# A change to a kernel

A Trainium2 kernel in raw Bass. Each change is traced through the code before it is run; then its result is given, and at the end why.

## The inputs

From the reference program:

~~~python
D_MODEL = 2048
BATCH = 1
SEQ = 256
DEPTH = 1
HEAD_DIM = 128
N_HEADS_A = 8
N_HEADS_B = 8
D_A = N_HEADS_A * HEAD_DIM
D_B = N_HEADS_B * HEAD_DIM
D_MIX = D_A + D_B
IDX_HEADS = 16
IDX_DIM = 64
DSA_TOPK_MAX = 256
MOBA_BLOCK = 256
MOBA_TOPK_MAX = 3
DSA_Q_CHUNK = 64
MOBA_Q_CHUNK = 16
RMS_EPS = 1e-6
NEG_INF = -1e30
COL_WIDTHS = [D_A, D_A, D_A, D_A,
              IDX_HEADS * IDX_DIM, IDX_DIM, IDX_HEADS,
              D_B, D_B, D_B, D_B]
D_IN = sum(COL_WIDTHS)
COL_SPLITS = [int(s) for s in np.cumsum(COL_WIDTHS)[:-1]]
D_MIX_2 = D_MODEL
RWKV_HEAD = 64
RWKV_WIDTH = D_MIX_2 // 2
RWKV_HEADS = RWKV_WIDTH // RWKV_HEAD
DECAY_LORA = 64
AAA_LORA = 64
GATE_LORA = 160
GN_EPS = 64e-5
QK_NOPE = 128
QK_ROPE = 64
V_HEAD = 128
MLA_WIDTH = D_MIX_2 - RWKV_WIDTH
MLA_HEADS = MLA_WIDTH // V_HEAD
Q_LORA = 512
KV_LORA = 512
ROPE_THETA = 10000.0
Q_BLOCK = 128
D_FF = 5632
CONV_W = 3
NORM_EPS = 1e-6
NEG_INF_2 = -1e30
D_IN_2 = sum(IN_SPLITS)
def setup_inputs(seed=0):
    out = dict(first_inputs(seed))
    for name, value in second_inputs(seed + 1).items():
        if name != "x":
            out[name + "_2"] = value
    return out
def setup_inputs(seed=0):
    import zlib
    import numpy as np
    out = dict(_drawn_inputs(seed))
    spreads = {}
    factors = {'b_ada': 5.589,
     'g_norm': 4.218,
     'q_norm_a': 8.0,
     'k_norm_a': 8.0,
     'k_norm_idx': 5.782,
     'q_norm_b': 8.0,
     'k_norm_b': 8.0,
     'rwkv_w2_2': 64.0,
     'rwkv_k_k_2': 27.481,
     'rwkv_gn_w_2': 16.184,
     'rwkv_gn_b_2': 45.61,
     'mla_q_norm_g_2': 8.0,
     'mla_kv_norm_g_2': 5.574,
     'ffn_conv_b_2': 27.61,
     'rwkv_k_a_2': 5.085,
     'rwkv_r_k_2': 3.729,
     'ffn_norm_g_2': 7.636}
    for name, (base, spread) in spreads.items():
        noise = np.random.default_rng([zlib.crc32(name.encode()), seed]).standard_normal(out[name].shape)
        drawn = base * np.exp(spread * noise) if base else spread * noise
        out[name] = jnp.asarray(drawn.astype(out[name].dtype))
    for name, factor in factors.items():
        out[name] = (out[name] * factor).astype(out[name].dtype)
    return out
~~~

## The kernel

This version passes the check below. Parts that the changes do not touch are left out, as marked.

~~~python
from contextlib import ExitStack
import numpy as np
import concourse.bass as bass
from concourse import mybir
F32 = mybir.dt.float32
F32R = mybir.dt.float32r
I32 = mybir.dt.int32
ALU = mybir.AluOpType
ACT = mybir.ActivationFunctionType
AX_X = mybir.AxisListType.X
ds = bass.ds
P = 128
# ... lines 13 to 34 left out
C = 64
NCH = L // C
# ... lines 37 to 73 left out
    def wait(self):
        self.eng.wait_ge(self.sem, self.value())
# ... lines 76 to 90 left out
    def wait(self, eng, name, step):
        eng.wait_ge(self.sem, step * len(self.names) + (self.names.index(name) + 1))
def build(nc, a, out):
    ctx = ExitStack()
    with ctx:
# ... lines 96 to 248 left out
        end_s = small[:, 264:296].rearrange("p (f c) -> p f c", c=NCH)
        mid_s = small[:, 296:328].rearrange("p (f c) -> p f c", c=NCH)
        fac = small[:, 328:360].rearrange("p (f c) -> p f c", c=NCH)
# ... lines 252 to 275 left out
        act_took, dve_took = sem("act_took"), sem("dve_took")
# ... lines 277 to 289 left out
        ki_var, ki_rstd, kix_ready, kixT_ready, kb_ready = map(sem, ["ki_var", "ki_rstd", "kix_ready", "kixT_ready", "kb_ready"])
# ... lines 291 to 321 left out
        pe_state, act_state, dve_state = sem("pe_state"), sem("act_state"), sem("dve_state")
# ... lines 323 to 586 left out
        def _(pool):
# ... lines 588 to 674 left out
            P_, S_ = Steps(pe_step, pe_names), Steps(pe_state, pe_state_names)
# ... lines 676 to 681 left out
            for c in range(NCH):
# ... lines 683 to 712 left out
        def _(pe):
# ... lines 714 to 730 left out
            def tok_chunk(n, pair, width, more=0, begin=lambda kk: None, rot=0, hx=HX):
                for q in range(PIECES):
                    wh, wl = view(WH, nth(n + q) % 2, width), view(WL, (n + q) % NSLOT, width)
                    for k in range(PK):
                        kk = q * PK + k
                        begin(kk)
# ... lines 737 to 742 left out
            def feat_chunk(n, pair, width, more=0, begin=lambda kk: None, pk=PK):
                for q in range(KT // pk):
                    wh, wl = view(WH, nth(n + q) % 2, width, pk), view(WL, (n + q) % NSLOT, width, pk)
                    for k in range(pk):
                        kk = q * pk + k
                        begin(kk)
# ... lines 749 to 755 left out
            def wide_chunk(n, first, width, more=0, begin=lambda kk: None, hx=HX):
                for q in range(PIECES):
                    wh, wl = view(WH, nth(n + q) % 2, width), view(WL, (n + q) % NSLOT, width)
                    for k in range(PK):
                        kk = q * PK + k
                        begin(kk)
# ... lines 762 to 793 left out
            def piece(n, q, token, first, width):
                if token:
                    i = (n - n_in) % IN_PIECES
                    if q == 3 and i == 3:
                        pe.wait_ge(act_took, 4)
# ... lines 799 to 832 left out
            def taken(ht, *turn):
                def begin(kk):
                    if kk % 2 == 0:
                        if turn and kk // 2 + 2 < 8:
                            turn[0](kk // 2 + 2)
                        pe.wait_ge(ht_ready, ht + kk // 2 + 1)
                return begin
            pe.wait_ge(consts_set, 1)
            pe.wait_ge(c_in, 16)
            pe.transpose(BANK[7][:, 0:KT], c_rows[0:KT, :], ident[0:KT, 0:KT]).then_inc(cT_ready, 1)
            pe.wait_ge(c_wide, 1)
            for n in range(4):
                mod_piece(n)
            def turn_in(g):
                pe.wait_ge(xn_ready, 2)
                if g >= 2:
                    pe.wait_ge(xT_taken, 2 * (g - 1))
                for f in range(2):
                    for t in range(TT):
                        last = pe.transpose(BANK[4 + g % 2][:, f * L + t * P:f * L + (t + 1) * P],
                                            XN[t][:, (2 * g + f) * P:(2 * g + f + 1) * P], ident[:])
                last.then_inc(xT_ready, 1)
            for n in range(4, 8):
                turn_in(2 * (n - 4))
                turn_in(2 * (n - 4) + 1)
                if n == 7:
                    pe.wait_ge(params_in, PARAM_DMAS * 16)
                    for g, r in enumerate(GROUP_ROWS):
                        last = pe.transpose(BANK[6][:, g * P:g * P + r], rows[0:r, g, :], ident[0:r, 0:r])
                    last.then_inc(colsT_ready, 1)
                mod_piece(n)
            for q in range(4):
                more = 8 * (q + 1)
                mod_cols(q)
                for i, (token, first, width) in enumerate(((False, 1, P), (True, 2, CH), (False, 4, CH), (True, 2, CH), (False, 6, CH))):
                    if q < 3:
                        for n in range(*((0, 3), (3, 4), (4, 5), (5, 6), (6, 8))[i]):
                            mod_piece(more + n)
                    piece(n_in + IN_PIECES * q + i, q, token, first, width)
                    if q == 3 and i == 1:
                        pe.wait_ge(kiT_taken, 1)
                        for t in range(TT):
                            last = pe.transpose(BANK[0][:, t * P:t * P + P], KIT[:, t * P:(t + 1) * P], ident[:])
                        last.then_inc(ki_ready, 1)
            pe.wait_ge(act_took, 6)
            pe.wait_ge(kix_ready, 4)
            for lo in range(2):
                for t in range(TT):
                    last = pe.transpose(BANK[4][:, lo * L + t * P:lo * L + (t + 1) * P], KIX[:, t, lo, :], ident[:])
            last.then_inc(kixT_ready, 1)
            def index_step(s):
                j, t = s // 2, s % 2
                w = (t + 1) * P
                if s == 0:
                    pe.wait_ge(headT_taken, 6)
                if s >= 2:
                    pe.wait_ge(relu_ready, s - 1)
                pe.matmul(BANK[4 + t][:, 0:2 * w].rearrange("p (a n) -> p a n", a=2), QI[:, j, t * P:(t + 1) * P], KB[:, :, 0:w],
                          start=True, stop=True).then_inc(idx_ready, 1)
            def index_from(s):
                def begin(kk):
                    if kk % 2 == 1:
                        index_step(s + kk // 2)
                return begin
            def turn_heads(b, c):
                pe.wait_ge(head_normed, b * 4 + c + 1)
                for g in range(2):
                    for f in range(2):
                        for t in range(TT):
                            h = 2 * g + f
# ... lines 903 to 926 stand in the diff
            def turn_y(g):
                if g < 4:
                    pe.wait_ge(out_taken, 4 * (g + 1))
                    if g:
                        pe.wait_ge(ht_ready, 8 + g)
                else:
                    if g == 4:
                        pe.wait_ge(out_taken, 4 * HEADS)
                    pe.wait_ge(ht_ready, 8 + g - 1)
                for f in range(2):
                    for t in range(TT):
                        last = pe.transpose(y_bank(g)[:, f * L + t * P:f * L + (t + 1) * P],
                                            Z1[:, g // 4, t, (2 * (g % 4) + f) * P:(2 * (g % 4) + f + 1) * P], ident[:])
                last.then_inc(xT_ready, 1)
            def gate_piece(h):
                ada_piece(n_gate + h, h, BANK[0])
                if h in Y_TURNS:
                    turn_y(Y_TURNS.index(h))
            attention_pe(pe, 2 * HEADS, 0,
                         lambda h, t: [(QT[:, h // HEADS, h % HEADS, t * P:(t + 1) * P],
                                        KTT[:, h // HEADS, h % HEADS, 0:(t + 1) * P])],
                         lambda h, k: V1[:, h // HEADS, k, (h % HEADS) * DH:(h % HEADS + 1) * DH], Pr, PTs,
                         gate_piece)
            def gate_chunk(g):
                o = slice(32 * g, 32 * g + 1)
                if g >= 2:
                    pe.wait_ge(gate_took, g - 1)
                pe.matmul(BANK[6 + g % 2][:, :], ones[o, :], gate_sum[o, :], start=True, stop=True).then_inc(gate_ready, 1)
            pe.wait_ge(row_took, 5)
            def y_turned(kk):
                if kk in (2, 4, 6, 8):
                    turn_y(kk // 2 + 3)
                if kk == 10:
                    gate_chunk(0)
                    gate_chunk(1)
                if kk % 2 == 0:
                    pe.wait_ge(ht_ready, 8 + max(kk // 2 + 1, 4))
            def turn_x(g, base, updated):
                pe.wait_ge(x_updated, updated + 2 * (g // 2 + 1))
                to_feature(X, g, 4, base)
            def row_of(bank, q):
                pe.wait_ge(xn_ready, 2 * (q + 1))
                for t in range(TT):
                    last = pe.matmul(BANK[bank][:, t * P:(t + 1) * P], ones, diag[:, t, :], start=True, stop=True)
                last.then_inc(row_ready, 1)
            def beside_out(c):
                if c == 0:
                    return y_turned
                def begin(kk):
                    if kk in (6, 10):
                        turn_x(2 * (c - 1) + (kk == 10), 16, 0)
                return begin
            for c in range(4):
                if c >= 2:
                    pe.wait_ge(x_updated, 2 * (c - 1))
                tok_chunk(n_wo + PIECES * c, c % 2, CH, begin=beside_out(c))
                if c == 0:
                    gate_chunk(2)
                    gate_chunk(3)
            def last_turns(base, updated, ht):
                def begin(kk):
                    if kk in (4, 6):
                        turn_x(6 + (kk == 6), base, updated)
                    if kk % 2 == 0:
                        pe.wait_ge(ht_ready, ht + kk // 2 + 1)
                return begin
            pe.wait_ge(x_updated, 6)
            wide_chunk(n_wag, 6, 3 * P, begin=last_turns(16, 0, 16), hx=HX2)
            row_of(1, 1)
            pe.wait_ge(xT_taken, 2 * 24)
            for j in range(3):
                if j == 2:
                    pe.wait_ge(act_took, ACT_RKV + 2)
                tok_chunk(n_c + PIECES * j, (2, 1, 2)[j], C_WIDTH[j], hx=HX2)
            def rkv_chunk(i, j):
                if not isinstance(i, int):
                    pe.wait_ge(raw_taken, i * 8 + (4 * j - 1))
                elif j == 0:
                    pe.wait_ge(raw_taken, 3)
                    pe.wait_ge(row_ready_taken, 1)
                    pe.wait_ge(act_took, ACT_RKV + 4)
                else:
                    pe.wait_ge(act_took, ACT_RKV + 6)
# ... lines 1010 to 1023 left out
            pe.wait_ge(act_took, ACT_RKV + 6)
# ... lines 1025 to 1040 left out
            for part, (n, stride) in enumerate(((n_uq, 192), (n_uq + 2, 192), (n_ukv, 256), (n_ukv + 2, 256))):
# ... lines 1042 to 1050 left out
                pe.wait_ge(act_took, ACT_RKV + 2 * (2 + 2 * part))
# ... lines 1052 to 1061 left out
                pe.wait_ge(act_took, ACT_RKV + 2 * (3 + 2 * part))
# ... lines 1063 to 1075 left out
            pe.wait_ge(act_took, ACT_RKV + 22)
# ... lines 1077 to 1098 left out
                if g < 3:
                    last.then_inc(g_ready, 1)
                else:
                    last.then_inc(piece_done, 2)
            def sums_and_gates(h):
                if 2 <= h < 6:
                    bonus_sum(h - 2)
                elif h >= 6:
                    gate_rank(h - 6)
            attention_pe(pe, HEADS, 2 * HEADS,
                         lambda h, t: [(QN[:, h, t * P:(t + 1) * P], KN[:, h, 0:(t + 1) * P]),
                                       (QPT[:, h // 2, t * P:(t + 1) * P], KPT[:, h % 2, 0:(t + 1) * P])],
                         lambda h, k: VM[:, k, h * DH:(h + 1) * DH], Pr2, PT2, sums_and_gates)
            gate_rank(2)
            gate_rank(3)
            pe.wait_ge(out_taken, 6 * HEADS)
            all_to_feature(YM, 8, 4, 31)
            pe.wait_ge(xT_taken, 2 * 35)
            P_ = Steps(pe_step, pe_names)
            A_, D_, L_ = Steps(act_step, act_names), Steps(dve_step, dve_names), Steps(pool_step, pool_names)
            S_, AS_, DS_ = Steps(pe_state, pe_state_names), Steps(act_state, act_state_names), Steps(dve_state, dve_state_names)
            halves = (slice(0, N), slice(N, P))
            chunk_of = lambda v, c: v[:, :, c * C:(c + 1) * C]
            def four(s, bank, c0, width, *terms):
                o = BANK[4 * s + bank][:, c0:c0 + 4 * width].rearrange("p (q n) -> p q n", q=4)
                for q in range(4):
                    for n, (x, y) in enumerate(terms):
                        for h in halves:
                            last = pe.matmul(o[h, q, :], x(h, q), y(h, q), start=(n == 0), stop=(n == len(terms) - 1))
                return last
            def of_set(v, s):
                return lambda h, q: v[h, 4 * s + q, :]
            def of_set_ra(c, s):
                return lambda h, q: RA[h, :, 4 * s + q, c * C:(c + 1) * C]
            def of_pair(v):
                return lambda h, q: v[h, q, :]
            unit = lambda h, q: I2[h, :]
            def products(c):
                a_, b_, k_, v_ = (chunk_of(v, c) for v in (KKn, Bv, RKV[:, 8:16], RKV[:, 16:24]))
                for s in range(2):
                    if c >= 1:
                        A_.wait(pe, f"X{LEVELS - 2}_{s}", c - 1)
                        D_.wait(pe, f"Z{LEVELS - 1}_{s}", c - 1)
                    P_.mark(four(s, 0, 0, 2 * C, (of_set(b_, s), of_set_ra(c, s))), f"LB_{s}")
                    P_.mark(four(s, 3, 0, C, (of_set(a_, s), of_set(b_, s))), f"L_{s}")
                for s in range(2):
                    P_.mark(four(s, 1, 0, 2 * C, (of_set(k_, s), of_set_ra(c, s))), f"AK_{s}")
                for s in range(2):
                    if c >= 2:
                        AS_.wait(pe, f"Y_{s}", c - 2)
                    four(s, 2, 0, N, (of_set(b_, s), unit))
                    P_.mark(four(s, 2, 4 * N, N, (of_set(k_, s), unit)), f"BK_{s}")
                for s in range(2):
                    A_.wait(pe, f"BK_{s}", c)
                    P_.mark(four(s, 2, 0, N, (of_set(v_, s), unit)), f"V_{s}")
            def state_step(m, c):
                par = c % 2
                ak = lambda s, i: (lambda h, q: AKr[par][s][h, q, i, :])
                lb = lambda s, i: (lambda h, q: LBr[par][s][h, q, i, :])
                r_ = chunk_of(RA[:, 0], c)
                for s in range(2):
                    if m == 1:
                        A_.wait(pe, f"V_{s}", min(c + 1, NCH - 1))
                        if c >= 1:
                            DS_.wait(pe, f"S_{s}", c - 1)
                        S_.mark(four(s, 2, 0, N, *([(of_set(chunk_of(KKn, c), s), of_pair(ST[s]))] if c else []),
                                     (ak(s, 1), of_pair(Vp[par][s]))), f"P1_{s}")
                    elif m == 2:
                        AS_.wait(pe, f"P1_{s}", c)
                        D_.wait(pe, f"Z{LEVELS - 1}_{s}", c)
                        S_.mark(four(s, 2, 4 * N, N, (of_pair(Zi[par][s]), of_pair(P1[s]))), f"U_{s}")
                    elif m == 3:
                        AS_.wait(pe, f"U_{s}", c)
                        S_.mark(four(s, 2, 0, N, *([(of_pair(ST[s]), of_set(r_, s))] if c else []), (of_pair(Us[s]), lb(s, 0)),
                                     (of_pair(Vp[par][s]), ak(s, 0))), f"Y_{s}")
                if m == 3 and c < NCH - 1:
                    for s in range(2):
                        tok = lambda i: (lambda h, q: BKt[par][s][h, (4 * i + q) * N:(4 * i + q + 1) * N])
                        S_.mark(four(s, 3, 0, N, (tok(0), of_pair(Us[s])), (tok(1), of_pair(Vp[par][s]))), f"S_{s}")
            pe.wait_ge(ops_ready, 5)
            pe.wait_ge(scan_masks, 1)
            for c in range(NCH):
                par = c % 2
                products(c)
                for m in range(1, LEVELS):
                    for s in range(2):
                        L_.wait(pe, f"M{m}_{s}", c)
                        if m == 1:
                            D_.wait(pe, f"X0_{s}", c)
                        else:
                            A_.wait(pe, f"X{m - 1}_{s}", c)
                        if m == 4 and c >= 1:
                            DS_.wait(pe, f"Sum_{s}", c - 1)
                        P_.mark(four(s, 3, 0, N, (of_pair(LM[s][m - 1]), of_pair(Xi[s]))), f"T{m}_{s}")
                    if c >= 1 and m < 3:
                        state_step(m, c - 1)
                    for s in range(2):
                        D_.wait(pe, f"T{m}_{s}", c)
                        if m == 1:
                            L_.wait(pe, f"Z0_{s}", c)
                            D_.wait(pe, f"AK_{s}", c)
                        if m < LEVELS - 1:
                            P_.mark(four(s, 0, 0, N, (of_pair(Zi[par][s]), of_pair(T2[s]))), f"X{m}_{s}")
# ... lines 1202 to 1208 stand in the diff
            pe.wait_ge(g_copied, 4)
            for g in range(4):
                pe.matmul(BANK[g][:, :], head_ones, YR[:, 2 * g:2 * g + 2, :], start=True, stop=True) \
                    .then_inc(y_sum, 1)
            def y_squares():
                for g in range(4):
                    pe.wait_ge(y_sq, g + 1)
                    last = pe.matmul(BANK[0][32 * g:32 * g + 32, :], head_rows, YQ[:, 2 * g:2 * g + 2, :], start=True, stop=True)
                last.then_inc(y_sum, 1)
            def y_spread():
                pe.wait_ge(y_rstd_sq, 1)
                pe.wait_ge(sel_set, 1)
                for g in range(4):
                    o = slice(32 * g, 32 * g + 32)
                    pe.matmul(BANK[g][:, :], head_sel[o, :], y_scale[o, :], start=True, stop=True).then_inc(y_sum, 1)
            def out2_piece(m, begin=lambda kk: None):
                c, q = WO2_ORDER[m]
                n = n_wo2 + m
                wh, wl = view(WH, nth(n) % 2, CH), view(WL, n % NSLOT, CH)
                for k in range(PK):
                    kk = q * PK + k
                    begin(kk)
                    split(n, k)
                    for t in range(TT):
                        o = slice(t * P, (t + 1) * P)
                        last = product(BANK[(4, 6, 0, 6)[c] + t][:, :], (HH[:, kk, o], HL[:, kk, o]),
                                       (wh[:, k, :], wl[:, k, :]), kk == KT // 2, kk == KT // 2 - 1)
                    done(k, last)
            def attended(kk):
                if kk % 2 == 0:
                    pe.wait_ge(ht_ready, 24 + (kk - 8) // 2 + 1)
            def recurred(kk):
                if kk % 2 == 0:
                    pe.wait_ge(g_took, kk + 2)
            out2_piece(0, attended)
            y_squares()
            out2_piece(1, attended)
            y_spread()
            for m in range(2, 4):
                out2_piece(m)
            pe.wait_ge(y_normed, 2)
            for m in range(4, 6):
                out2_piece(m)
            for m in range(6, 8):
                out2_piece(m, recurred)
            for m in range(8, 4 * PIECES):
                if m == 12:
                    pe.wait_ge(x_updated, 8 + 4)
                if m in (9, 10, 11, 12, 13, 14):
                    turn_x(m - 9, 35, 8)
                out2_piece(m)
            def turns3(kk):
                last_turns(35, 8, 28)(kk)
                if kk == 12:
                    row_of(7, 2)
            def gate_up(i, begin=lambda kk: None):
                pe.wait_ge(raw_taken, i * 4 + RAW_C)
                wide_chunk(n_gu, 0, CH, more=i * (2 * PIECES), begin=begin, hx=HX3)
                if isinstance(i, int):
                    pe.wait_ge(row_ready_taken, 2)
                pe.wait_ge(up_taken, i * 4 + 1)
                wide_chunk(n_gu + PIECES, 4, CH, more=i * (2 * PIECES), hx=HX3)
            gate_up(0, begin=turns3)
# ... lines 1272 to 1294 left out
        def _(act):
# ... lines 1296 to 1316 left out
            def read_chunk(n, pair, dsts, func=ACT.Copy, more=0, width=CH, parts=P):
                act.wait_ge(piece_done, more + (n + PIECES))
                for t, dst in enumerate(dsts):
                    act.activation(dst, BANK[2 * pair + t][0:parts, 0:width], func).then_inc(act_took, 1)
# ... lines 1321 to 1370 left out
                act.wait_ge(mod_ready, q + 1)
                for k in range(4 * q, 4 * q + 4):
                    act.activation(xT[:, k, :], xT[:, k, :], ACT.Identity, bias=mod[:, k:k + 1],
                                   scale=gs[:, k:k + 1]).then_inc(x_scaled, 1)
                high(n + 1)
                if q == 3:
                    act.wait_ge(piece_done, n + 1)
                    act.activation(KIT, BANK[1][:, 0:L], ACT.Copy).then_inc(kiT_taken, 1)
                high(n + 2)
                high(n + 3)
                if q < 3:
                    high(n + 4)
            def take_stage(i):
                act.wait_ge(piece_done, n_in + 3 * IN_PIECES + 2 * i + 2)
                for t in range(TT):
                    act.activation(stage[:, i, t, :], BANK[2 + t][:, :], ACT.Copy).then_inc(act_took, 1)
            def take_queries(j):
                act.wait_ge(piece_done, n_in + 3 * IN_PIECES + 2 * j + 3)
                for t in range(TT):
                    act.activation(QI[:, 4 * j + 2 * t:4 * j + 2 * t + 2, :].rearrange("p a n -> p (a n)"),
                                   BANK[4 + 2 * j + t][:, :], ACT.Copy).then_inc(act_took, 1)
            def head_root(b, j):
                act.wait_ge(head_var, b * 4 + j)
                hr = hrstd[:, 8 * ((j - 1) % 2):8 * ((j - 1) % 2) + 8]
                sqrt_of(hr, hr).then_inc(head_rstd, 1)
            def take_heads(b, c):
                act.wait_ge(headT_ready, b * 4 + c + 1)
                dst = QT if c < 2 else KTT
                for g in range(2):
                    h = 4 * (c % 2) + 2 * g
                    act.activation(dst[:, ds(b, 1), h:h + 2, :].rearrange("p o a n -> p (o a n)"),
                                   BANK[4 + 2 * (c % 2) + g][:, :], ACT.Copy,
                                   scale=qgain[:, ds(b + (0 if c < 2 else 2), 1)]).then_inc(headT_taken, 1)
            act.wait_ge(ki_ready, 1)
            for t in range(TT):
                act.activation(KI[:, t, :], BANK[0][:, t * P:t * P + KW], ACT.Copy).then_inc(act_took, 1)
            take_stage(0)
            high(n_in + 4 * IN_PIECES - 1)
            take_queries(0)
            act.wait_ge(ki_var, 1)
            sqrt_of(krstd, krstd).then_inc(ki_rstd, 1)
            high(n_br + 2 * PIECES)
            take_stage(1)
            head_root(0, 1)
            high(n_br + 2 * PIECES + 1)
            take_queries(1)
            act.wait_ge(kixT_ready, 1)
            act.activation(KB.rearrange("p a n -> p (a n)"), BANK[4][:, :], ACT.Copy).then_inc(kb_ready, 1)
            def index_relu(s):
                t = s % 2
                w = (t + 1) * 2 * P
                act.wait_ge(idx_ready, s + 1)
                if s >= 2:
                    act.wait_ge(relu_used, s - 1)
                act.activation(relu[:, t, 0:w], BANK[4 + t][:, 0:w], ACT.Relu).then_inc(relu_ready, 1)
            for b in range(2):
                more = b * (8 * PIECES)
                for j in range(8):
                    if b == 0 and j < 2:
                        continue
                    n, pair = n_br + PIECES * j, j % 2
                    scoring = b == 0 and j in (5, 6)
# ... lines 1433 to 1440 stand in the diff
                        high(n + 4, more, **relus(2))
                        high(n + 5, more, **relus(3))
                    if j < 4:
                        if j >= 2:
                            act.wait_ge(headT_ready, b * 4 + (j - 1))
                        read_chunk(n, pair, [stage[:, j % 2, t, :] for t in range(TT)], more=more)
                    elif j < 6:
                        read_chunk(n, pair, [V1[:, ds(b, 1), t, (j - 4) * CH:(j - 3) * CH].rearrange("p o n -> p (o n)")
                                             for t in range(TT)], more=more)
# ... lines 1450 to 1456 stand in the diff
            def take_y(g):
                act.wait_ge(xT_ready, 8 + g + 1)
                act.activation(HH[:, 2 * g:2 * g + 2, :].rearrange("p k n -> p (k n)"), y_bank(g)[:, :],
                               ACT.Copy).then_inc(xT_taken, 2)
            def gate_then_high(h):
                if h in Y_TURNS:
                    take_y(Y_TURNS.index(h))
                if h == 2 * HEADS - 1:
                    act.wait_ge(piece_done, n_gate + KT)
                    act.activation(gate_sum, BANK[0][:, :], ACT.Copy).then_inc(row_took, 1)
                if h >= 2 * HEADS - 2:
                    high(n_wo + h - (2 * HEADS - 2))
            attention_act(act, 2 * HEADS, 0, S_sb, Pr, PTs, gate_then_high)
            take_y(4)
            take_y(5)
            high(n_wo + 2)
            take_y(6)
            take_y(7)
            high(n_wo + 3)
            def squares(c, junk, base):
                for t in range(TT):
                    act.wait_ge(x_updated, base + 2 * c + t + 1)
                    act.activation(junk[:, t, c * CH:(c + 1) * CH], X[:, t, c * CH:(c + 1) * CH], ACT.Square,
                                   accum_out=sq4[:, 4 * t + c:4 * t + c + 1]).then_inc(ssq_ready, 1)
            def norm_act(q):
                act.wait_ge(var_ready, q + 1)
                sqrt_of(rstd, rstd).then_inc(rstd_ready, 1)
            gains2 = [col("attn_norm_g_2", k) for k in range(KT)]
            rest_then_next(n_wo, rest=False)
            for c in range(1, 4):
                n = n_wo + PIECES * c
                high(n + 2)
                squares(c - 1, XN2, 0)
                high(n + 3)
                take_one(hf2, 2 * c - 2, 16, 16, gains2)
                high(n + 4)
                take_one(hf2, 2 * c - 1, 16, 16, gains2)
                high(n + 5)
            high(n_wag + 2)
            squares(3, XN2, 0)
            for t in range(TT):
                act.dma_start(pos_i[:, t:t + 1], a["positions_2"][0, t * P:(t + 1) * P].rearrange("(p o) -> p o", o=1)) \
                   .then_inc(pos_in, 16)
            take_one(hf2, 6, 16, 16, gains2)
            take_one(hf2, 7, 16, 16, gains2)
            high(n_wag + 3)
            norm_act(1)
            rest_then_next(n_wag, rest=False)
            act.wait_ge(rstd_ready, 2)
            for j in range(3):
                rest_then_next(n_c + PIECES * j)
                act.wait_ge(piece_done, n_c + PIECES * (j + 1))
                for t in range(TT):
                    for (b0, b1), which, (c0, c1) in C_PARTS[j]:
                        dst = KPE[:, t, :] if which == 2 else CQ[:, 2 * which + t, c0:c1]
                        ins = act.activation(dst, BANK[2 * (2, 1, 2)[j] + t][:, b0:b1], ACT.Copy, scale=rstd[:, t:t + 1])
                    ins.then_inc(act_took, 1)
                if j == 0:
                    act.wait_ge(wag_ready, 3)
                    act.activation(HWA[0:64, :], HWA[0:64, :], ACT.Tanh).then_inc(rw_mid, 1)
                if j == 1:
                    act.wait_ge(ang_ready, 1)
                    act.activation(ang.rearrange("p s t n -> p (s t n)"), turns.rearrange("p s t n -> p (s t n)"),
                                   ACT.Sin).then_inc(trig_ready, 1)
            for j in range(4):
                act.wait_ge(act_took, ACT_RKV + 6)
# ... lines 1523 to 1546 left out
            for part in range(4):
                dst, o = (QN, KN)[part // 2], 4 * (part % 2)
                act.wait_ge(lora_ready, part + 1)
                for t in range(TT):
                    act.activation(dst[:, o + 2 * t:o + 2 * t + 2, :].rearrange("p a n -> p (a n)"), BANK[t][:, :],
                                   ACT.Copy, scale=scale if part < 2 else 1.0).then_inc(act_took, 1)
                act.wait_ge(piece_done, n_uq + 2 * (part + 1))
                for t in range(TT):
                    if part < 2:
                        act.activation(QPE[:, t, part * 256:(part + 1) * 256], BANK[2 + t][:, 0:256], ACT.Copy,
                                       scale=scale).then_inc(act_took, 1)
                    else:
                        act.activation(VM[:, t, (part - 2) * CH:(part - 1) * CH], BANK[2 + t][:, :],
                                       ACT.Copy).then_inc(act_took, 1)
                if part == 0:
                    act.wait_ge(kk_raw, 1)
                    act.activation(sqk, KKn[:, :, :], ACT.Square).then_inc(kk_sq, 1)
                elif part == 1:
                    act.wait_ge(fac_raw, 1)
                    act.activation(small[:, 328:360], small[:, 328:360], ACT.Exp, scale=-DECAY).then_inc(fac_ready, 1)
                    act.wait_ge(decay_summed, 1)
                    act.activation(Lw[:, :, :], Lw[:, :, :], ACT.Exp, scale=-DECAY).then_inc(exc_ready, 1)
                elif part == 2:
                    act.wait_ge(kk_var, 1)
                    act.activation(sqk, sqk, ACT.Sqrt).then_inc(kk_rstd, 1)
                    act.wait_ge(k_mod, 1)
                    act.activation(EXr, El, ACT.Exp, scale=-DECAY).then_inc(ex_ready, 1)
                    act.wait_ge(ex_ready, 1)
                    act.activation(El, El, ACT.Exp, scale=DECAY).then_inc(en_ready, 1)
            take_feature([QPT[:, k, :] for k in range(4)], 29)
            def gate_out(g):
                if g == 0:
                    act.wait_ge(ops_ready, 5)
                if g < 3:
                    act.wait_ge(g_ready, g + 1)
                else:
                    act.wait_ge(piece_done, n_wo2)
                act.activation(G[:, 2 * g:2 * g + 2, :].rearrange("p f n -> p (f n)"), BANK[g % 2][:, :],
                               ACT.Copy).then_inc(g_copied, 1)
            attention_act(act, HEADS, 2 * HEADS, S2, Pr2, PT2, lambda h: gate_out(h - 6) if h >= 6 else None)
            gate_out(2)
            gate_out(3)
            for g in range(4):
                act.wait_ge(xT_ready, 31 + g + 1)
                act.activation(YMT[:, 2 * g:2 * g + 2, :].rearrange("p f n -> p (f n)"), BANK[4 + (31 + g) % 2][:, :],
                               ACT.Copy).then_inc(xT_taken, 2)
            P_, A_ = Steps(pe_step, pe_names), Steps(act_step, act_names)
            S_, AS_ = Steps(pe_state, pe_state_names), Steps(act_state, act_state_names)
            def take(name, s, c, bank, c0, dst):
                P_.wait(act, f"{name}_{s}", c)
                A_.mark(act.activation(dst, BANK[4 * s + bank][:, c0:c0 + dst.shape[1]], ACT.Copy), f"{name}_{s}")
            def take_state(m, c):
                for s in range(2):
                    name, c0 = ("P1", "U", "Y")[m - 1], (0, 4 * N, 0)[m - 1]
                    dst = (P1[s], Us[s], YR[:, 4 * s:4 * s + 4, c * C:(c + 1) * C])[m - 1]
                    S_.wait(act, f"{name}_{s}", c)
                    AS_.mark(act.activation(dst, heads4(BANK[4 * s + 2][:, c0:c0 + 4 * N]), ACT.Copy), f"{name}_{s}")
            flat4 = lambda v: v.rearrange("p q n -> p (q n)")
            for c in range(NCH):
                for s in range(2):
                    if c >= 2:
                        S_.wait(act, f"S_{s}", c - 2)
                    take("BK", s, c, 2, 0, BKt[c % 2][s])
                for s in range(2):
                    take("V", s, c, 2, 0, flat4(Vp[c % 2][s]))
                for m in range(1, LEVELS):
                    if c >= 1 and m < 3:
                        take_state(m, c - 1)
                    if m < LEVELS - 1:
                        for s in range(2):
# ... lines 1617 to 1626 stand in the diff
                act.activation(YQ[:, 2 * g:2 * g + 2, :], YR[:, 2 * g:2 * g + 2, :], ACT.Square).then_inc(y_sq, 1)
            high(n_wo2 + 1)
            act.wait_ge(y_var, 1)
            sqrt_of(y_scale, y_scale).then_inc(y_rstd_sq, 1)
            high(n_wo2 + 2)
            for g in range(4):
                act.wait_ge(y_normed, g + 1)
                for k in (2 * g, 2 * g + 1):
                    act.activation(YR[:, k, :], YR[:, k, :], ACT.Identity, bias=col("rwkv_gn_b_2", k),
                                   scale=col("rwkv_gn_w_2", k)).then_inc(y_scaled, 1)
                if g >= 1:
                    high(n_wo2 + 2 + g)
            gains3 = [col("ffn_norm_g_2", k) for k in range(KT)]
            for m in range(6, 4 * PIECES + 2):
                if 11 <= m <= 16:
                    take_one(hf4, m - 11, 35, 28, gains3)
                if m - 2 in WO2_END[:3]:
                    squares(WO2_END.index(m - 2), XJ, 8)
                high(n_wo2 + m)
            high(n_gu + 2)
            squares(3, XJ, 8)
            take_one(hf4, 6, 35, 28, gains3)
            take_one(hf4, 7, 35, 28, gains3)
            high(n_gu + 3)
            norm_act(2)
            act.dma_start(fg_row, a["final_norm_g_2"].rearrange("(o n) -> o n", o=1).to_broadcast([P, D])).then_inc(fg_in, 16)
            def gate_up(i, rest=True):
                more = i * (2 * PIECES)
                rest_then_next(n_gu, more, rest=rest)
                rest_then_next(n_gu + PIECES, more)
                act.wait_ge(conv_ready, i + 1)
                act.activation(CV.rearrange("p f n -> p (f n)"), CV.rearrange("p f n -> p (f n)"),
                               ACT.Silu).then_inc(gate_act, 1)
            gate_up(0, rest=False)
            with act.Fori(1, FF // CH) as i:
                gate_up(i)
            with act.Fori(0, FT // PK - 1) as i:
                rest_then_next(n_dn, i * PIECES)
            rest_then_next(n_dn + PIECES * (FT // PK - 1), following=False)
            for c in range(4):
                squares(c, XN3, 16)
            norm_act(3)
        @block.vector
        def _(dve):
            own = Chain(dve, dve_chain_s)
            def inverse_mean(dst, src, width, eps=EPS):
                own.link(dve.tensor_scalar(dst, src, 1.0 / width, eps, ALU.mult, ALU.add))
                return dve.reciprocal(dst, dst)
            def norm_dve(q):
                if q:
                    dve.wait_ge(ssq_ready, 2 + 8 * q)
                    own.link(dve.tensor_reduce(ss, sq4.rearrange("p (t c) -> p t c", t=TT), AX_X, ALU.add))
                else:
                    dve.wait_ge(ssq_ready, 2)
                inverse_mean(rstd, ss, D).then_inc(var_ready, 1)
            def make_diag(q):
                dve.wait_ge(rstd_ready, q + 1)
                for t in range(TT):
                    dve.tensor_scalar(diag[:, t, :], ident[:], rstd[:, t:t + 1], None, ALU.mult).then_inc(xn_ready, 1)
            def split_one(hf, g, base, first, hx=HX):
                k = slice(first + 2 * g, first + 2 * g + 2)
                dve.wait_ge(xT_taken, 2 * (base + g + 1))
                own.link(dve.tensor_copy(hx[:, 0, k, :], hf[:, g % 2]))
# ... lines 1690 to 1735 left out
            dve.wait_ge(act_took, 2)
# ... lines 1737 to 1790 left out
            for b in range(2):
                for j in range(4):
# ... lines 1793 to 1795 left out
                    dve.wait_ge(act_took, 4 * (j + 1) if b == 0 and j < 2 else b * 16 + 6 + 2 * (j + 1))
# ... lines 1797 to 1899 left out
            dve.wait_ge(act_took, ACT_RKV + 6)
# ... lines 1901 to 1955 left out
            own.link(dve.tensor_tensor(fac[:, :, 0:NCH - 1], fac[:, :, 0:NCH - 1], mid_s[:, :, 1:NCH], ALU.add))
            dve.tensor_copy(small[:, 505:506], small[:, 328:329]).then_inc(fac_raw, 1)
            dve.tensor_tensor(fl(Lw[:, :, :]), fl(El), fl(Lw[:, :, :]), ALU.subtract).then_inc(decay_summed, 1)
            dve.wait_ge(act_took, ACT_RKV + 14)
# ... lines 1960 to 2001 left out
            S_, DS_ = Steps(pe_state, pe_state_names), Steps(dve_state, dve_state_names)
# ... lines 2003 to 2006 left out
            for c in range(NCH):
# ... lines 2008 to 2168 left out
~~~

## The check

Each version is built for the chip and then run in the instruction-level simulator with its race detector on. The run must end, and the outputs must be finite and agree with the reference within bounds. A version can fail by a data race, a semaphore race, a deadlock, NaN or inf, wrong values, a read of memory that it has not written, or a refusal by the build. The simulator fills memory that was never written with NaN and refuses most reads of bytes that still belong to an earlier tile.

## Change 1, to the kernel above

~~~diff
--- before.py
+++ after.py
@@ -903,24 +903,25 @@
                             last = pe.transpose(BANK[4 + 2 * (c % 2) + g][:, f * L + t * P:f * L + (t + 1) * P],
                                                 stage[:, c % 2, t, h * P:(h + 1) * P], ident[:])
                 last.then_inc(headT_ready, 1)
-            def first_heads(kk):
-                if kk == 6:
-                    pe.wait_ge(kb_ready, 1)
-                    turn_heads(0, 0)
+            def first_heads(c):
+                def begin(kk):
+                    if kk == 6:
+                        if c == 0:
+                            pe.wait_ge(kb_ready, 1)
+                        turn_heads(0, c)
+                return begin
             for b in range(2):
                 for j in range(8):
                     if b == 0 and j < 2:
                         continue
                     pe.wait_ge(act_took, 4 if b == 0 and j == 2 else b * 16 + 6 + 2 * j - 2)
                     begin = lambda kk: None
-                    if b == 0 and j == 2:
-                        begin = first_heads
+                    if b == 0 and j in (2, 3):
+                        begin = first_heads(j - 2)
                     elif b == 0 and j in (5, 6):
                         begin = index_from(8 * (j - 5))
                     tok_chunk(n_br + PIECES * j, j % 2, CH, more=b * (8 * PIECES), begin=begin)
-                    if 1 <= j <= 4:
-                        if b == 0 and j == 2:
-                            pe.wait_ge(act_took, 10)
+                    if (1 if b else 3) <= j <= 4:
                         turn_heads(b, j - 1)
             pe.wait_ge(c_wide, 2)
             pe.wait_ge(act_took, ACT_RKV)
@@ -1202,7 +1203,9 @@
                         P_.mark(four(s, 1, 0, N, (of_pair(T2[s]), of_pair(Zi[par][s]))), f"Z{m}_{s}")
                     if c >= 1 and m == 3:
                         state_step(m, c - 1)
-            for m in (1, 2, 3):
+                    if c == NCH - 1 and m == 4:
+                        state_step(1, c)
+            for m in (2, 3):
                 state_step(m, NCH - 1)
             for s in range(2):
                 AS_.wait(pe, f"Y_{s}", NCH - 1)
@@ -1433,8 +1436,8 @@
                     relus = lambda p: dict(first=lambda s: index_relu(8 * (j - 5) + 2 * p + s)) if scoring else {}
                     high(n + 2, more, **relus(0))
                     high(n + 3, more, **relus(1))
-                    if b == 0 and j == 2:
-                        take_heads(0, 0)
+                    if b == 0 and j in (2, 3):
+                        take_heads(0, j - 2)
                     if 1 <= j <= 4:
                         head_root(b, j)
                     if b == 0 or j < 7:
@@ -1450,7 +1453,7 @@
                     else:
                         read_chunk(n, pair, [Z1[:, ds(b, 1), t, (j - 6) * CH:(j - 5) * CH].rearrange("p o n -> p (o n)")
                                              for t in range(TT)], func=ACT.Silu, more=more)
-                    if 1 <= j <= 4:
+                    if (1 if b else 3) <= j <= 4:
                         take_heads(b, j - 1)
             act.wait_ge(piece_done, n_gate)
             act.dma_start(gate_row, a["b_ada"][0:1, 2 * D:3 * D].to_broadcast([P, D])).then_inc(bgate_in, 16)
@@ -1617,10 +1620,12 @@
                             take(f"X{m}", s, c, 0, 0, flat4(Xi[s]))
                     if c >= 1 and m == 3:
                         take_state(m, c - 1)
-            for m in (1, 2, 3):
-                take_state(m, NCH - 1)
+                    if c == NCH - 1 and m == 4:
+                        take_state(1, c)
             for g in range(4):
                 act.activation(HH[:, 8 + 2 * g:10 + 2 * g, :], YMT[:, 2 * g:2 * g + 2, :], ACT.Copy).then_inc(y_hi, 1)
+            for m in (2, 3):
+                take_state(m, NCH - 1)
             high(n_wo2)
             for g in range(4):
                 act.wait_ge(y_centred, g + 1)
~~~

### Trace

1. The diff, hunk by hunk.
- PE, `first_heads(c)`: becomes a factory. `turn_heads(0, 0)` runs at kk 6 of chunk j=2, and `turn_heads(0, 1)` moves from after chunk j=2 to kk 6 of chunk j=3 (banks 6 and 7, `stage[:, 1]`, `head_normed`, `headT_ready`). The wait `act_took >= 10` is removed.
- PE, scan: `state_step(1, NCH - 1)` moves from after the loop into trip c = NCH-1 at the end of m == 4. The tail keeps m = 2, 3. It touches bank 4s+2, `S_`, `DS_` and `A_`.
- ACT, heads: `take_heads(0, 1)` moves from after the j=2 read into j=3, after `high(n + 3)`. It touches banks 6 and 7 and `headT_taken`. Its loop-end condition becomes `(1 if b else 3) <= j <= 4`.
- ACT, scan: `take_state(1, NCH - 1)` moves to the end of m == 4. The four `HH` copies (`y_hi`) now precede `take_state(2)` and `take_state(3)`.

2. The removed wait. Is `act_took >= 10` still met before banks 6 and 7 are written? On ACT the counts are KI 2, `take_stage(0)` 4, `take_queries(0)` 6, `take_stage(1)` 8 and `take_queries(1)` 10. The last one reads banks 6 and 7. Chunk j=3 opens with `pe.wait_ge(act_took, ... b * 16 + 6 + 2 * j - 2)` = 10. The transposes at kk 6 come after it, so this closes.

3. Is each transpose issued once and taken once? For b=0, j=2 gives c=0, j=3 gives c=1 inside the chunk and c=2 after it, and j=4 gives c=3. For b=1, j=1..4 gives c=0..3. ACT has the same sequence, so `headT_ready` and `headT_taken` keep their order. `index_step(0)` waits `headT_taken >= 6`, which is heads 0, 1 and 2, and that covers banks 4 and 5. Chunk j=3 accumulates with pair 1, banks 2 and 3, as `read_chunk` shows with `BANK[2 * pair + t]`. Transposes into 6 and 7 clear no bits there, since the Trainium skill's PSUM page limits a clear to the written bank and quadrants.

4. Can j=3 deadlock? PE at kk 6 waits `head_normed >= 2`. That depends on `head_root(0, 2)`, which ACT issues in j=2 before its read. ACT's `take_heads(0, 1)` waits for `headT_ready >= 2`, which PE gives at kk 6. ACT prepared the first two pieces of j=3 as `high(n + 4)` and `high(n + 5)` in j=2. Nothing printed that PE needs before kk 6 lies behind `take_heads(0, 1)`.

5. Stage and bank reuse. `read_chunk` of j=3 writes `stage[:, 1]` after `act.wait_ge(headT_ready, b * 4 + (j - 1))` = 2, so the transposes have read it. `turn_heads(0, 2)` rewrites banks 4 and 5 after `head_normed >= 3`. Its root, `head_root(0, 3)`, stands after `take_heads(0, 0)` on ACT. `turn_heads(0, 3)` rewrites 6 and 7 with `head_normed >= 4`, whose root is later than `take_heads(0, 1)`. The DVE lines that link root to normed are left out, and the move leaves that chain untouched. The first hunk closes.

6. The scan on PE, with L = 256 and C = 64, so NCH = 4 and the last trip is c=3. The line defining LEVELS is left out. A 64-wide doubling product takes six factors, Z0 to Z5, so LEVELS = 6 fits and m runs 1..5. X is made for m = 1..4.

7. Bank 4s+2 over trip c=3. `products(3)` waits `AS_.wait(pe, f"Y_{s}", c - 2)`, i.e. Y of chunk 1, then writes BK and V. At m=1 `state_step(1, 2)` writes P1 at columns 0..4N, and at m=2 U goes to 4N..8N. At m=3 `state_step(3, 2)` runs `four(s, 2, 0, N, ...)` marked `Y_{s}`, so Y of chunk 2 sits in columns 0..4N. The added `state_step(1, 3)` writes P1 with `four(s, 2, 0, N, ...)`, the same columns. Who makes sure ACT has read Y of chunk 2 first?

8. ACT's side. At m=3 it runs `take(f"X{m}", ...)` for s = 0, 1, and only then `take_state(m, c - 1)`, which reads `BANK[4 * s + 2][:, 0:4N]` into `YR` and marks `Y_{s}` on `AS_`. At m=4 it takes X4. So on ACT the order is X3_0, X3_1, Y_0, Y_1, X4_0, X4_1.

9. PE waits between Y(2) and the new P1(3):
- `L_.wait(pe, "M4_s", 3)` is Pool.
- `A_.wait(pe, "X3_s", 3)` is ACT, but its increment precedes the Y reads, so it says nothing about them.
- `DS_.wait(pe, "Sum_s", 2)` and `D_.wait(pe, "T4_s", 3)` are DVE.
- In `state_step(1, 3)`, `A_.wait(pe, "V_s", 3)` is from the beginning of the trip, and `DS_.wait(pe, "S_s", 2)` is DVE.

None is the `AS_` mark `Y_{s}` of step 2.

10. Could the DVE waits carry the order? `S_2` updates `ST`, whose readers are PE matmuls, and it follows PE's `S_` marks. Those show that Y was produced, not that ACT consumed it. The printed DVE declaration is `S_, DS_ = Steps(pe_state, ...), Steps(dve_state, ...)`, with no `AS_`. Most of the DVE scan body is left out, but the data it handles (T, Z, ST) does not involve ACT's Y read.

11. How was the earlier position ordered? With m=5 in between, PE executed `A_.wait(pe, f"X{m - 1}_{s}", c)` for X4. ACT takes X4 after both Y reads, and its queue is strict FIFO. P1 of chunks 1 and 2 has the explicit `AS_` wait in `products` before it. The move to m == 4 places P1 ahead of the X4 wait, so that cover is lost.

12. Consequence: a PE write to bank 2 (s=0) or bank 6 (s=1) is unordered against the ACT read of the same columns. The Trainium skill's PSUM page makes a TensorE write and a ScalarE read of one bank and quadrant in the same cycle a collision. It also guards by bank and quadrant. In usual timing ACT may finish Y during T4, X4 and Z4, but timing is no order.

13. Remaining places. `take_state(1, 3)` writes `P1[s]` after the U(2) matmuls, by PE program order behind `S_` P1 step 3. Mark orders within `S_` and `AS_` stay P1, U, Y. The `HH` copies need `YMT`, which ACT wrote before the scan; PE waited for those writes (`xT_taken`, 2 * 35) before it gave the scan marks that ACT has since waited for, and PE's wait for U only lengthens. Whether HH shares bytes with scan buffers is in lines left out. Where DVE marks `S_2` relative to T5 is also left out; if it came after T5, PE would stall at P1, but nothing printed shows that.

14. Weighing. The head hunks close on `act_took >= 10` at j=3. The scan hunk leaves P1 of chunk 3 unordered with ACT's read of Y of chunk 2 in the same PSUM columns. The possible DVE stall and HH aliasing are unseen. The forecast is a data race on PSUM, reported by the race detector.

Verdict before the run: it fails with a data race (chance of passing: 12 in 100).

### Result

The version failed with a data race.

~~~text
PsumBankConflict: PSUM bank conflict (core 0): PE WRITE(bank2) and the earlier Activation READ(bank2) both use PSUM bank 2, partitions 0-31, and nothing orders them: the earlier instruction is Activation instruction #651 and engine PE is only synchronized with Activation instructions through #650.
Prior Instruction I-11017 : ACT Activation wait:S[pe_state]>=21 out=[dt.float32@YR_54_set+128:[[2048, 128], [256, 4], [1, 64]]] in=[dt.float32@bank2_set:[[512, 128], [1, 256]], 0, 1, 0] func=ActivationFunctionType.Copy  update:S[act_state]++1
Current Instruction I-7819 :  PE Matmult wait:S[dve_state]>=11 out=[dt.float32@bank2_set:[[512, 64], [1, 64]]] in=[dt.float32@arena_61_set+20992:[[25600, 64], [1, 64]], dt.float32@RA_65_set+2240:[[4096, 64], [1, 64]]] start_tensor_calc=True stop_tensor_calc=False tile_size=(64, 64) tile_position=(0, 0) 
~~~

## Trying a fix

Steps 9 and 12 found this fault. Activation #651 reads `bank2` into `YR` on `pe_state` 21, the mark of `Y_0` of chunk 2; #650 is likely `X3_1`. PE I-7819 waits only `dve_state` 11. The repair must make P1 wait for `AS_` mark `Y_{s}` of the preceding chunk, for both sets, at the write itself.

~~~diff
--- before.py
+++ after.py
@@ -1162,4 +1162,5 @@
                         A_.wait(pe, f"V_{s}", min(c + 1, NCH - 1))
                         if c >= 1:
+                            AS_.wait(pe, f"Y_{s}", c - 1)
                             DS_.wait(pe, f"S_{s}", c - 1)
                         S_.mark(four(s, 2, 0, N, *([(of_set(chunk_of(KKn, c), s), of_pair(ST[s]))] if c else []),
~~~

ACT's Y read now precedes P1 in banks 2 and 6. No cycle appears: PE issued Y of chunk 2 at m == 3, and ACT takes it before X4. For chunks 1 and 2 the wait repeats what `products` already supplied. PE reached the write behind `dve_state` 11, so a stall on `S_0` is unlikely. The remaining risk is the earlier `HH` copies, whose bytes may overlap scan buffers still read by the tail; their allocation is left out. Chance of passing: 77 in 100.

The patched version passed the check.

The run confirms that the added order is enough and that neither the `S_0` stall nor an `HH` overlap shows up in the simulator; the patched version was not run on a chip. The patch cures the fault. It gives up only the overlap of P1 of chunk 3 with ACT's read of Y. For chunks 1 and 2 its wait is redundant. The printed lines show no other place to mend.

## Why change 1 failed

The deciding rule is the one in the message, and the Trainium skill's PSUM page agrees: TensorE writing and ScalarE reading one bank and quadrant together raises an error and mostly gives wrong reads. Before the change, P1 of the last chunk came after the whole m loop, so PE had also waited, if `LEVELS` is 6 as step 6 guessed, for the X4 takes, which ACT issues after the Y reads. The failing version was not run on a chip.

The trace in hindsight. The forecast was right. Step 9 decided it, and steps 7 and 8, which supply the columns and ACT's order, hold. Step 6 rests on a guess, `LEVELS = 6`, whose line is left out, and step 11's use of m = 5 depends on it. Step 10 rests partly on the left-out DVE scan body; the message settles it, since even behind the DVE wait PE knows ACT only through an instruction before the Y read. The two doubts of step 13, a DVE stall at P1 and `HH` sharing bytes with scan buffers, are settled for the simulator: the patched version keeps both placements and adds only the wait. The trace named no certain second fault.

To carry over. When a PSUM write is moved earlier in a software pipeline, find the last access of the same bank and quadrant by another engine that used to come before it, and check that the waits the writing engine has passed by the new place still cover that access, directly or through a third engine. A wait for the access itself, or for a later compute instruction on its engine, does. A wait for an earlier step of that engine does not cover it.
